# Late query heads stored to DRAM and taken up again during attention: rotary steps, table reload and the turn schedule of the last projection group

A Trainium2 kernel in Tile, reviewed for correctness before it was run.

## The reference

~~~python
import jax, jax.numpy as jnp
from jax import lax
import numpy as np
D_MODEL = 1024
BATCH = 1
SEQ = 1024
DEPTH = 1
CTX_LEN = 256
GRID_W = 64
D_CONV = 1024
CONV_W = 3
N_Q_HEADS = 8
N_KV_HEADS = 2
HEAD_DIM = 128
GROUP = N_Q_HEADS // N_KV_HEADS
ROPE_THETA = 10000.0
D_FF = 2816
Q_BLOCK = 128
EPS = 1e-6
N_MOD = 9
Q_W = N_Q_HEADS * HEAD_DIM
KV_W = N_KV_HEADS * HEAD_DIM
PIECE_WIDTHS = (D_CONV, D_CONV, D_CONV, Q_W, KV_W, KV_W, 2 * D_MODEL)
D_IN = int(sum(PIECE_WIDTHS))
SPLITS = tuple(int(s) for s in np.cumsum(PIECE_WIDTHS)[:-1])
kernel_name = "hybrid_shortconv_gqa_macaron_dit_layer"
def rms_norm(x, g):
    xf = x.astype(jnp.float32)
    y = xf * lax.rsqrt(jnp.mean(xf * xf, axis=-1, keepdims=True) + EPS)
    return (y * g.astype(jnp.float32)).astype(x.dtype)
def modulate(h, shift, scale):
    return h * (1.0 + scale) + shift
def swiglu(h, w_in, w_out):
    a, b = jnp.split(h @ w_in, 2, axis=-1)
    return (jax.nn.silu(a) * b) @ w_out
def axial_rope_tables(n_tokens):
    rows = n_tokens // GRID_W
    row = jnp.repeat(jnp.arange(rows), GRID_W).astype(jnp.float32)
    col = jnp.tile(jnp.arange(GRID_W), rows).astype(jnp.float32)
    n_freq = HEAD_DIM // 4
    inv = ROPE_THETA ** (-jnp.arange(n_freq, dtype=jnp.float32) / n_freq)
    ang = jnp.stack([row[:, None] * inv, col[:, None] * inv], axis=1)
    return jnp.cos(ang), jnp.sin(ang)
def apply_axial_rope(x, cos, sin):
    xs = x.reshape(x.shape[:3] + (2, 2, HEAD_DIM // 4))
    x1, x2 = xs[..., 0, :], xs[..., 1, :]
    c = cos[None, :, None].astype(x.dtype)
    s = sin[None, :, None].astype(x.dtype)
    out = jnp.stack([x1 * c - x2 * s, x2 * c + x1 * s], axis=-2)
    return out.reshape(x.shape)
def short_conv(u, w):
    L = u.shape[1]
    pad = CONV_W // 2
    up = jnp.pad(u, ((0, 0), (pad, pad), (0, 0)))
    y = up[:, 0:L] * w[0]
    for j in range(1, CONV_W):
        y = y + up[:, j:j + L] * w[j]
    return y
def conv_branch(bg, cg, vc, conv_w):
    return bg * short_conv(cg * vc, conv_w)
def gqa_attend(q, k, v):
    s = jnp.einsum('btkgd,blkd->bkgtl', q, k, preferred_element_type=jnp.float32) * (HEAD_DIM ** -0.5)
    p = jax.nn.softmax(s, axis=-1).astype(v.dtype)
    return jnp.einsum('bkgtl,blkd->btkgd', p, v)
def latent_attention(q_lat, k_all, v_all):
    B, S = q_lat.shape[:2]
    nblk = S // Q_BLOCK
    qb = q_lat.reshape(B, nblk, Q_BLOCK, N_KV_HEADS, GROUP, HEAD_DIM).swapaxes(0, 1)
    ob = lax.map(lambda qi: gqa_attend(qi, k_all, v_all), qb)
    return ob.swapaxes(0, 1).reshape(B, S, Q_W)
def split_heads(q, k, v, q_g, k_g):
    B, L = q.shape[:2]
    q = rms_norm(q.reshape(B, L, N_Q_HEADS, HEAD_DIM), q_g)
    k = rms_norm(k.reshape(B, L, N_KV_HEADS, HEAD_DIM), k_g)
    v = v.reshape(B, L, N_KV_HEADS, HEAD_DIM)
    return q, k, v
def merge_branches(y_conv, o_attn, gate_logits, w_bc, w_ba, w_out):
    g_conv, g_attn = jnp.split(jax.nn.sigmoid(gate_logits), 2, axis=-1)
    return (g_conv * (y_conv @ w_bc) + g_attn * (o_attn @ w_ba)) @ w_out
def setup_inputs(seed: int = 0) -> dict:
    key = jax.random.key(seed)
    ks = jax.random.split(key, 24)
    def nrm(k, shape, scale):
        return jax.random.normal(k, shape, jnp.float32) * scale
    def gain(k, shape):
        return 1.0 + 0.1 * jax.random.normal(k, shape, jnp.float32)
    L = DEPTH
    return {
        "x": nrm(ks[0], (BATCH, SEQ, D_MODEL), 1.0),
        "c": nrm(ks[1], (BATCH, D_MODEL), 1.0),
        "ctx": nrm(ks[2], (BATCH, CTX_LEN, D_MODEL), 1.0),
        "c_ctx": nrm(ks[3], (D_MODEL,), 1.0),
        "w_mod": nrm(ks[4], (L, D_MODEL, N_MOD * D_MODEL), 0.5 * D_MODEL ** -0.5),
        "b_mod": nrm(ks[5], (L, N_MOD * D_MODEL), 0.02),
        "norm1_g": gain(ks[6], (L, D_MODEL)),
        "norm2_g": gain(ks[7], (L, D_MODEL)),
        "norm3_g": gain(ks[8], (L, D_MODEL)),
        "ffn1_w_in": nrm(ks[9], (L, D_MODEL, 2 * D_FF), D_MODEL ** -0.5),
        "ffn1_w_out": nrm(ks[10], (L, D_FF, D_MODEL), D_FF ** -0.5),
        "w_in": nrm(ks[11], (L, D_MODEL, D_IN), D_MODEL ** -0.5),
        "conv_w": nrm(ks[12], (L, CONV_W, D_CONV), CONV_W ** -0.5),
        "q_norm_g": gain(ks[13], (L, HEAD_DIM)),
        "k_norm_g": gain(ks[14], (L, HEAD_DIM)),
        "w_branch_conv": nrm(ks[15], (L, D_CONV, D_MODEL), D_CONV ** -0.5),
        "w_branch_attn": nrm(ks[16], (L, Q_W, D_MODEL), Q_W ** -0.5),
        "w_out": nrm(ks[17], (L, D_MODEL, D_MODEL), D_MODEL ** -0.5),
        "ffn2_w_in": nrm(ks[18], (L, D_MODEL, 2 * D_FF), D_MODEL ** -0.5),
        "ffn2_w_out": nrm(ks[19], (L, D_FF, D_MODEL), D_FF ** -0.5),
        "final_g": gain(ks[20], (D_MODEL,)),
    }
def reference(x, c, ctx, c_ctx, w_mod, b_mod, norm1_g, norm2_g, norm3_g,
              ffn1_w_in, ffn1_w_out, w_in, conv_w, q_norm_g, k_norm_g,
              w_branch_conv, w_branch_attn, w_out, ffn2_w_in, ffn2_w_out, final_g):
    B, S, _ = x.shape
    cos, sin = axial_rope_tables(S)
    cx = ctx
    for layer in range(DEPTH):
        last = layer == DEPTH - 1
        mod_lat = (jax.nn.silu(c) @ w_mod[layer] + b_mod[layer])[:, None, :]
        mod_ctx = (jax.nn.silu(c_ctx) @ w_mod[layer] + b_mod[layer])[None, None, :]
        ml = jnp.split(mod_lat, N_MOD, axis=-1)
        mc = jnp.split(mod_ctx, N_MOD, axis=-1)
        x = x + 0.5 * ml[2] * swiglu(modulate(rms_norm(x, norm1_g[layer]), ml[0], ml[1]),
                                      ffn1_w_in[layer], ffn1_w_out[layer])
        cx = cx + 0.5 * mc[2] * swiglu(modulate(rms_norm(cx, norm1_g[layer]), mc[0], mc[1]),
                                        ffn1_w_in[layer], ffn1_w_out[layer])
        hx = modulate(rms_norm(x, norm2_g[layer]), ml[3], ml[4])
        hc = modulate(rms_norm(cx, norm2_g[layer]), mc[3], mc[4])
        bg_l, cg_l, vc_l, q_l, k_l, v_l, gt_l = jnp.split(hx @ w_in[layer], SPLITS, axis=-1)
        bg_c, cg_c, vc_c, q_c, k_c, v_c, gt_c = jnp.split(hc @ w_in[layer], SPLITS, axis=-1)
        y_conv_l = conv_branch(bg_l, cg_l, vc_l, conv_w[layer])
        q_l, k_l, v_l = split_heads(q_l, k_l, v_l, q_norm_g[layer], k_norm_g[layer])
        q_c, k_c, v_c = split_heads(q_c, k_c, v_c, q_norm_g[layer], k_norm_g[layer])
        q_l = apply_axial_rope(q_l, cos, sin)
        k_l = apply_axial_rope(k_l, cos, sin)
        k_all = jnp.concatenate([k_c, k_l], axis=1)
        v_all = jnp.concatenate([v_c, v_l], axis=1)
        o_l = latent_attention(q_l, k_all, v_all)
        x = x + ml[5] * merge_branches(y_conv_l, o_l, gt_l, w_branch_conv[layer],
                                       w_branch_attn[layer], w_out[layer])
        if not last:
            y_conv_c = conv_branch(bg_c, cg_c, vc_c, conv_w[layer])
            o_c = gqa_attend(q_c.reshape(B, cx.shape[1], N_KV_HEADS, GROUP, HEAD_DIM), k_c, v_c)
            o_c = o_c.reshape(B, cx.shape[1], Q_W)
            cx = cx + mc[5] * merge_branches(y_conv_c, o_c, gt_c, w_branch_conv[layer],
                                             w_branch_attn[layer], w_out[layer])
            cx = cx + 0.5 * mc[8] * swiglu(modulate(rms_norm(cx, norm3_g[layer]), mc[6], mc[7]),
                                            ffn2_w_in[layer], ffn2_w_out[layer])
        x = x + 0.5 * ml[8] * swiglu(modulate(rms_norm(x, norm3_g[layer]), ml[6], ml[7]),
                                      ffn2_w_in[layer], ffn2_w_out[layer])
    return rms_norm(x, final_g)
_drawn_inputs = setup_inputs
def setup_inputs(seed=0):
    import zlib
    import numpy as np
    out = dict(_drawn_inputs(seed))
    spreads = {}
    factors = {'ctx': 8.0,
     'c_ctx': 5.192,
     'b_mod': 2.722,
     'norm1_g': 3.453,
     'norm3_g': 4.015,
     'q_norm_g': 8.0,
     'k_norm_g': 8.0}
    for name, (base, spread) in spreads.items():
        noise = np.random.default_rng([zlib.crc32(name.encode()), seed]).standard_normal(out[name].shape)
        drawn = base * np.exp(spread * noise) if base else spread * noise
        out[name] = __import__('jax').numpy.asarray(drawn.astype(out[name].dtype))
    for name, factor in factors.items():
        out[name] = (out[name] * factor).astype(out[name].dtype)
    return out
~~~

## The kernel before

This version passed the check below.

Parts that the change does not touch are left out, as marked.

~~~python
import math
from contextlib import ExitStack
import concourse.bass as bass
import concourse.tile as tile
from concourse import mybir
from concourse._compat import with_exitstack
from concourse.masks import make_identity
F32 = mybir.dt.float32
F32R = mybir.dt.float32r
I32 = mybir.dt.int32
AF = mybir.ActivationFunctionType
ALU = mybir.AluOpType
AX = mybir.AxisListType
PSUM = bass.MemoryType.PSUM
DRAM = bass.MemoryType.DRAM
P = 128
D = 1024
KD = D // P
L = 1024
CT = 256
FF = 2816
NH = FF // P
HD = 128
NQ = 8
NKV = 2
EPS = 1e-6
SCALE = HD ** -0.5
D_IN = 6656
O_BG, O_CG, O_VC, O_Q, O_K, O_V, O_GC, O_GA = 0, 1024, 2048, 3072, 4096, 4352, 4608, 5632
C0, C1, CC = ("l", 0, 512), ("l", 512, 512), ("c", 0, CT)
A_BUFS = 38
W_BUFS = 4
AHEAD = 3
FILLS = (24,) + 4 * (11,) + 11 * (10,)
SIDE_FROM = 12
STEPS = (0, 4, 4, 4, 4, 4, 4, 4, 4, 4, 4, 3, 13)
WAIT = 4
AH1, HALVES, WH = 12, 8, (4, 5, 6, 7, 12, 13, 14, 15, 20, 21, 22, 23)
RESIDENT, AH2, AH3 = 2, 9, 12
SLOT = 1024
LAG = 4
# ... lines 42 to 68 left out
):
# ... lines 70 to 82 left out
    const = ctx.enter_context(tc.tile_pool(name="const", bufs=1))
    apool = ctx.enter_context(tc.tile_pool(name="apool", bufs=A_BUFS))
    wpool = ctx.enter_context(tc.tile_pool(name="wpool", bufs=5))
    tpool = ctx.enter_context(tc.tile_pool(name="tpool", bufs=11))
    spool = ctx.enter_context(tc.tile_pool(name="spool", bufs=4))
    psum = ctx.enter_context(tc.tile_pool(name="psum", bufs=4, space=PSUM))
    dram = ctx.enter_context(tc.tile_pool(name="dram", bufs=1, space=DRAM))
    n_tiles = [0]
    def uniq(s):
        n_tiles[0] += 1
        return f"{s}_{n_tiles[0]}"
    def atile(name, shape=(P, SLOT), dt=F32):
        return apool.tile(list(shape), dt, tag="A", name=uniq(name))
    def ttile(name, n=512, dt=F32):
        t = tpool.tile([P, 512], dt, tag="t", name=uniq(name))
        return t[:, :n]
    def small(name, n, dt=F32):
        return spool.tile([P, n], dt, tag=f"s{n}_{name}", name=uniq(name))
    def ps_s(n=512):
        return psum.tile([P, 512], F32, tag="s", name=uniq("ps"), bufs=5)[:, :n]
    def ps_t(n=512):
        return psum.tile([P, 512], F32, tag="t", name=uniq("pt"), bufs=2)[:, :n]
    def ps_o(n=512):
        return psum.tile([P, 512], F32, tag="o", name=uniq("po"), bufs=1)[:, :n]
# ... lines 107 to 110 left out
    def transpose(out, in_, pinned=False):
        n = in_.shape[0]
        inst = pe.transpose(out, in_, ident[:n, :n])
        if pinned or in_order[0]:
            tc.keep_in_program_order(inst)
    def load(out, in_, pinned=False):
        inst = sp.dma_start(out=out, in_=in_)
        if pinned:
            tc.keep_in_program_order(inst)
    ident = const.tile([P, P], F32, name="ident")
    make_identity(nc, ident[:])
    ones = const.tile([P, 1], F32, name="ones")
# ... lines 123 to 125 left out
    same4 = const.tile([P, P], F32, name="same4")
    dve.tensor_copy(out=same4[:].rearrange("p (g i) -> p g i", i=32), in_=same[:, None, :].to_broadcast([P, 4, 32]))
    cols = const.tile([P, P], F32, name="cols")
    bcol = const.tile([P, 72], F32, name="bcol")
# ... lines 130 to 147 left out
    silu_c = const.tile([P, 16], F32, name="silu_c")
    act.activation(out=silu_c[:], in_=cols[:, :16], func=AF.Silu)
    modl = const.tile([P, 72], F32, name="modl")
    modc = const.tile([P, 40], F32, name="modc")
# ... lines 152 to 163 left out
    def load_w(src, shape, lo_eng=None, pinned=False):
        raw = wpool.tile([P, SLOT], F32, tag="raw", name=uniq("raw"), bufs=3)
        hi = wpool.tile([P, SLOT], F32R, tag="wh", name=uniq("wh"), bufs=W_BUFS)
        lo = wpool.tile([P, SLOT], F32R, tag="wl", name=uniq("wl"), bufs=W_BUFS)
# ... lines 168 to 222 left out
    def bcast(y, n):
# ... lines 224 to 226 left out
        return pr
    def later_mod(m, halves=(0, 1), streams=None):
        if streams is None:
            streams = (0, 1) if m < 5 else (0,)
# ... lines 231 to 317 left out
    def norm_gain(name, m, gname):
        g = {}
        for s in "l" if m >= 5 else "lc":
            g[s] = const.tile([P, 8], F32, name=f"{name}_{s}")
# ... lines 322 to 329 left out
    def half_gate(name, m):
        g = {}
        for s, mod in (("l", modl), ("c", modc)):
            if s == "c" and m >= 5:
                continue
            t = const.tile([P, 8], F32, name=f"{name}_{s}")
# ... lines 336 to 392 left out
    def out_pieces(w, js, spare=False):
        ws = {}
        for j in js:
            t = atile("raw") if spare else wpool.tile([P, SLOT], F32, tag="raw", name=uniq("raw"), bufs=3)
            load(t[:], w[j * P : (j + 1) * P, :])
            for half in range(2):
                wt = wpool.tile([P, 2, 512], F32R, tag="wh", name=uniq("wo"), bufs=W_BUFS)
# ... lines 400 to 402 left out
    class Winograd:
# ... lines 404 to 419 left out
        def norm0(self, in_place=False):
# ... lines 421 to 435 left out
            yield
        def square(self, d, ch=C1, pinned=False):
            accs, n = self.accs.setdefault(ch, []), self.n_squares.get(ch, 0)
            sq = ttile("sq" if n else "sq_acc")
# ... lines 440 to 473 left out
        def cols(self, src, spare=False):
            t = atile("raw") if spare else wpool.tile([P, SLOT], F32, tag="raw", name=uniq("raw"), bufs=3)
            load(t[:].rearrange("p (k n) -> p k n", n=P), src.rearrange("(k p) n -> p k n", p=P))
            return t[:, :512], t[:, 512:]
        def part(self, src, tag="wl"):
            t = wpool.tile([P, 2, 512], F32R, tag=tag, name=uniq(tag), bufs=W_BUFS)
            split(src, t[:, 0], t[:, 1], self.lo_eng)
            return t
        def lefts(self, pairs, side_from):
            cols = self.cols
            def two_halves(a, b, half):
                t = wpool.tile([P, SLOT], F32, tag="raw", name=uniq("raw"), bufs=3)
# ... lines 486 to 547 left out
        def product(self, i, ps=None):
# ... lines 549 to 554 left out
            return ps
        def first(self):
            u, c = ttile("u"), ttile("c")
            act.copy(out=u, in_=self.product(1))
            dve.tensor_add(out=c, in0=u, in1=self.product(2))
            return u, c
        def start(self, norm):
            n, m, ts = self.n_ahead, 2, []
            for j in range(0, n, m):
                for i in range(j, min(j + m, n)):
                    t = wpool.tile([P, 2, 512], F32, tag="wh", name=uniq("uc"), bufs=W_BUFS)
# ... lines 566 to 581 left out
        def put_aside(self, t):
            ucd = dram.tile([P, 2, 512], F32, name=uniq("ucd"))
# ... lines 584 to 758 left out
    def row_products(w, rows, add, after=lambda i, k: None, halves=False):
# ... lines 760 to 764 left out
        def part_of_w(*kmlr):
            t = wpool.tile([P, 2, 512], F32, tag="raw", name=uniq("raw"), bufs=3)[:, : kmlr[1]]
# ... lines 767 to 770 left out
        def parts(src, where):
            if where == "t":
                t = ttile("rh", dt=F32R), ttile("rl", dt=F32R)
            else:
                if where == "kept":
                    t = atile("kept", (P, 2, 512), F32R)
                else:
                    t = wpool.tile([P, 2, 512], F32R, tag=where, name=uniq(where), bufs=W_BUFS)
# ... lines 779 to 783 left out
        def fetches(i, g):
# ... lines 785 to 788 left out
            elif i == 1:
                rows.fetch(0, 0, g + 5)
                rows.fetch(0, 1, g + 2)
        def sums(i, g):
            n = len(groups)
            if i == 2 and g >= 2 or i == 1 and g < 2:
# ... lines 795 to 891 left out
    xd = dram.tile([KD, P, L], F32, name="xd")
# ... lines 893 to 922 left out
    gain1 = {s: const.tile([P, 8], F32, name=f"gain1_{s}") for s in "lc"}
# ... lines 924 to 1035 left out
    for i in range(7):
# ... lines 1037 to 1041 left out
        for ch in (C0, C1):
            for k in range(2 * i, 2 * i + 2) if i < 4 else ():
                sp.dma_start(out=xd[k, :, ch[1] : ch[1] + 512], in_=xs(k, ch))
        strict[0] = False
    ssc = small("rs_a", 2)
# ... lines 1047 to 1049 left out
    run(norm1, 1)
    half1.late = norm1
    run(turn_tokens(CC, tx))
    load_vectors(1, [
# ... lines 1054 to 1056 left out
    cxd = dram.tile([2, P, 4 * CT], F32, name="cxd")
    cad = dram.tile([2, P, 4 * CT], F32, name="cad")
    hd = dram.tile([NH, P, L], F32, name="hd")
    zd = dram.tile([KD, P, L], F32, name="zd")
    yd = dram.tile([KD, P, L], F32, name="yd")
    gcd = dram.tile([KD, P, L], F32, name="gcd")
    gad = dram.tile([KD, P, L], F32, name="gad")
    for i in range(2):
        sp.dma_start(out=cxd[i], in_=xc.t[i][:].rearrange("p a b -> p (a b)"))
    hc = Context("h1ch", F32R), Context("h1cl", F32R)
    normc = modulated_norm(xc, *hc, CC, gain1, mods, 0, yc)
# ... lines 1068 to 1077 left out
    def side(j, bank=ps_o):
        pc = bank()
        def do(i, w):
            if i not in (0, 1, 2, 4):
                return
            dst, k0 = pc[:, :CT] if i in (1, 2) else pc[:, CT:], 4 * (i in (2, 4))
            for k in range(4):
                wh, wl = (w[:, v, k * P : (k + 1) * P] for v in range(2))
                xh, xl = hc[0](k0 + k), hc[1](k0 + k)
                matmul(dst, wh, xh, start=k0 + k == 0, stop=False)
                matmul(dst, wh, xl, start=False, stop=False)
                matmul(dst, wl, xh, start=False, stop=k0 + k == 7)
            if i == 4:
                if j % 2 == 0:
# ... lines 1092 to 1098 left out
    def spill(a, b, j, ch):
        act.activation(out=a, in_=a, func=AF.Silu)
        dve.tensor_mul(out=a, in0=a, in1=b)
        sp.dma_start(out=hd[j, :, ch[1] : ch[1] + 512], in_=a)
    c_acc = Context("cacc")
    def context_rows(j):
        raws = []
        for i in (j - 1, j):
            t = atile("raw")
            load(t[:], ffn1_w_out[0, i * P : (i + 1) * P, :])
            raws.append(t)
        return raws
    def context_parts(j, raws):
        ws = {}
        for i, t in zip((j - 1, j), raws):
            for half in range(2):
                wt = wpool.tile([P, 2, 512], F32R, tag="wh", name=uniq("wo"), bufs=W_BUFS)
# ... lines 1116 to 1138 left out
    for j in range(NH):
# ... lines 1140 to 1144 left out
        spill(c, b, j, C0)
        spill(*half1.third(u, v), j, C1)
        run(steps, STEPS[min(j, len(STEPS) - 1)])
        if j == SIDE_FROM - 1:
            for i in range(SIDE_FROM):
# ... lines 1150 to 1166 left out
    def context_residual():
        context_last(ps_o)
        for i in range(2):
            sp.dma_start(out=cad[i], in_=c_acc.t[i][:].rearrange("p a b -> p (a b)"))
        yield
        for d in range(0, KD, 2):
            t, a = ttile("cx"), ttile("ca")
            of = lambda x: x[d // 4, :, (d % 4) * CT : (d % 4 + 2) * CT]
            sp.dma_start(out=a, in_=of(cad))
            sp.dma_start(out=t, in_=of(cxd))
            for e in range(2):
                ae, te = (x[:, e * CT : (e + 1) * CT] for x in (a, t))
                dve.scalar_tensor_tensor(
                    out=te, in0=ae, scalar=gate1["c"][:, d + e : d + e + 1], in1=te, op0=ALU.mult, op1=ALU.add
                )
            sp.dma_start(out=of(cxd), in_=t)
            yield
    wi = w_in[0]
# ... lines 1185 to 1198 left out
    cx_steps = context_residual()
    residual = {(2, 4): (C0, 0), (1, 6): (C0, 4), (6, 2): (C1, 0), (5, 2): (C1, 4)}
    def after1(i, k):
        def done(ds, ch):
            for d in ds:
                sp.dma_start(out=xd[d, :, ch[1] : ch[1] + 512], in_=xs(d, ch))
                mix.square(d, ch)
        if (i, k) in residual:
            ch, d0 = residual[i, k]
            for d in range(d0, d0 + 4):
                sp.dma_start(out=xs(d, ch), in_=xd[d, :, ch[1] : ch[1] + 512])
        if (i, k) == (5, 0):
            gain2.update(norm_gain("gain2", 3, "g2"))
# ... lines 1212 to 1216 left out
        if k == NH // 2:
            if i == 7:
                done(range(4, KD), C0)
                run(norms2, 1)
                done(range(4, KD), C1)
            elif i == 3:
                done(range(4), C1)
        if i == 3 and k in (2, 6):
            run(norms2, 5)
# ... lines 1226 to 1230 left out
    for i in range(2):
        sp.dma_start(out=xc.t[i][:].rearrange("p a b -> p (a b)"), in_=cxd[i])
    normc2 = modulated_norm(xc, h_ctx[0], h_ctx[1], CC, gain2, mods, 3)
    def mixed():
        u, a0 = mix.next_first()
        v, b0 = mix.second(u)
        a1, b1 = mix.third(u, v)
        return (C0, a0, b0), (C1, a1, b1)
    def gate(dst, j, ch, g):
        act.activation(out=g, in_=g, func=AF.Sigmoid)
        sp.dma_start(out=dst[j, :, ch[1] : ch[1] + 512], in_=g)
    rope_t = []
    hgt = ttile("hg")
    hg = hgt[:, : 2 * HD].rearrange("p (a b) -> p a b", a=2)
    q_sums, q_half = (hgt[:, 2 * HD + i * 64 : 2 * HD + (i + 1) * 64] for i in range(2))
    q_scale = const.tile([P, 64], F32, name="qscale")
    k_sums, k_half, k_scale = (hgt[:, 3 * HD + i * 16 : 3 * HD + (i + 1) * 16] for i in range(3))
# ... lines 1248 to 1251 left out
    def rope_tables(g):
        for i, t in enumerate(rope_t):
            sp.dma_start(out=t[:], in_=rope[i])
        pool.tensor_mul(out=rope_t[0][:], in0=rope_t[0][:], in1=hg[:, None, g].to_broadcast([P, KD, HD]))
        halves = lambda t: t.rearrange("p t (a b f) -> p t a b f", a=2, b=2)
        for half in range(2):
            for a in range(2):
                sn = halves(rope_t[1][:])[:, :, a, half]
                gain = halves(hg[:, None, g])[:, :, a, 1 - half]
                pool.tensor_mul(out=sn, in0=sn, in1=gain.to_broadcast([P, KD, 32]))
    rope_d = dram.tile([2, P, KD, HD], F32, name="roped")
    def all_tables(g):
        if not g:
            rope_t.extend(atile("rope", (P, KD, HD)) for _ in range(2))
        rope_tables(g)
        if not g:
            for i, t in enumerate(rope_t):
                sp.dma_start(out=rope_d[i], in_=t[:])
    for i in range(KD):
        u = atile("u")
        for ch, cg, vc in mixed():
            dve.tensor_mul(out=u[:, ch[1] : ch[1] + 512], in0=cg, in1=vc)
        run(normc2, 2)
        if i > 5:
            all_tables(i - 6)
        if i > 2:
            run(late_steps, 4)
        for ch, bg, gc in mixed():
            if i > 2:
                run(late_steps, 5)
            gate(gcd, i, ch, gc)
            o = ch[1]
            y = ttile("y")
            dve.tensor_scalar(out=y, in0=u[:, o : o + 512], scalar1=col("w1", i), scalar2=None, op0=ALU.mult)
            for j in (0, 2):
                a, b = max(o, 1 - j), min(o + 512, L + 1 - j)
                ya = y[:, a - o : b - o]
                dve.scalar_tensor_tensor(
                    out=ya, in0=u[:, a + j - 1 : b + j - 1], scalar=col(f"w{j}", i), in1=ya, op0=ALU.mult, op1=ALU.add
                )
            dve.tensor_mul(out=y, in0=y, in1=bg)
            sp.dma_start(out=yd[i, :, o : o + 512], in_=y)
        if i % 2:
            for ch, g0, g1 in mixed():
                gate(gad, i - 1, ch, g0)
                gate(gad, i, ch, g1)
    def query_tables():
        for i, t in enumerate(rope_t):
            sp.dma_start(out=t[:], in_=rope_d[i])
    def q_scales(h0):
        scales(*(x[:, 8 * h0 : 8 * h0 + 32] for x in (q_scale, q_half, q_sums)))
    def scales(y, t, a):
        dve.tensor_scalar(out=a, in0=a, scalar1=HD * EPS, scalar2=None, op0=ALU.add)
        rsqrt_into(y, t, a)
    turn_banks = [ps_t, ps_o]
    def heads2(xs, ch, g, dst, sums=None, scale=None, fine=False):
        s, o, n = ch
        nt = n // P
        sq = ttile("hsq")
        ss = small("ss", 2 * nt)[:] if sums is None else sums
        tile_of = lambda h, t: xs[:, h, t * HD : (t + 1) * HD]
        part = lambda a: a.rearrange("p (c b f) -> p c b f", b=2, f=32)
        table = lambda i: rope_t[i][:, o // P : o // P + nt].rearrange("p t d -> p (t d)")
        for h in range(2):
            for t in range(nt):
                act.activation(
                    out=sq[:, t * HD : (t + 1) * HD], in_=tile_of(h, t),
                    func=AF.Square, accum_out=ss[:, nt * h + t : nt * h + t + 1],
                )
            if fine and not h:
                yield
        yield
        if s == "c":
            a = small("ssa", 2 * nt)
            dve.tensor_scalar(out=a[:], in0=ss, scalar1=HD * EPS, scalar2=None, op0=ALU.add)
            scale = rsqrt_cols(a[:], 2 * nt)
        else:
            for h in range(2):
                sw, xh = ttile("hsw"), xs[:, h]
                for half in range(2):
                    dve.tensor_mul(
                        out=part(sw)[:, :, half], in0=part(xh)[:, :, 1 - half], in1=part(table(1))[:, :, half],
                    )
                if fine:
                    yield
                dve.tensor_mul(out=xh, in0=xh, in1=table(0))
                if fine:
                    yield
                dve.tensor_add(out=xh, in0=xh, in1=sw)
                if h == 0:
                    yield
        yield
        if scale is not None:
            for h in range(2):
                for t in range(nt):
                    xi, yi = tile_of(h, t), scale[:, nt * h + t : nt * h + t + 1]
                    if s == "c":
                        dve.scalar_tensor_tensor(out=xi, in0=xi, scalar=yi, in1=hg[:, g], op0=ALU.mult, op1=ALU.mult)
                    else:
                        act.activation(out=xi, in_=xi, func=AF.Copy, scale=yi)
            yield
        for h in range(2):
            pt = turn_banks[h](n)
            for t in range(nt):
                transpose(pt[:, t * P : (t + 1) * P], tile_of(h, t), pinned=True)
            dst(h, pt)
            if fine and not h:
                yield
        yield
    by_tokens = lambda a: a.rearrange("p (t h d) -> p t h d", h=2, d=HD)
    by_heads = lambda a: a.rearrange("p h (t d) -> p t h d", d=HD)
    v_ctx, k_ctx = atile("vc", (P, 4, 256), F32R), atile("kc", (P, 4, CT), F32R)
    k_lat, v_lat = [], {}
    qd = dram.tile([NQ, P, L], F32, name="qd")
    kd, vd = (dram.tile([2, 2, P, L], F32, name=name) for name in ("kd", "vd"))
# ... lines 1367 to 1386 left out
    act.copy(out=by_heads(kx), in_=by_tokens(context_256(load_256(O_K))))
    kx = heads2(kx, CC, 1, lambda h, pt: split(pt, k_ctx[:, 2 * h], k_ctx[:, 2 * h + 1]))
    def v_tile(kt):
        if kt < 2:
            return v_ctx[:, kt], v_ctx[:, 2 + kt]
        return tuple(t[:, (kt - 2) % 4] for t in v_lat[(kt - 2) // 4])
    class TokenPairs:
        def __init__(self, groups):
            self.source, self.ready = self.rights(groups), []
        def part(self, src, negate=False):
            t = wpool.tile([P, 2, 512], F32R, tag="wl", name=uniq("tw"), bufs=W_BUFS)
            if negate:
                act.activation(out=t[:, 0], in_=src, func=AF.Copy, scale=-1.0)
                dve.scalar_tensor_tensor(
                    out=t[:, 1], in0=src, scalar=-1.0, in1=t[:, 0].bitcast(F32), op0=ALU.mult, op1=ALU.subtract
# ... lines 1402 to 1405 left out
        def rows(self, o, h, tag, bufs):
            t = wpool.tile([P, SLOT], F32, tag=tag, name=uniq("raw"), bufs=bufs)
            for half in range(2):
                r = (4 * half + 2 * h) * P
                load(
                    t[:, half * 512 : (half + 1) * 512].rearrange("p (k n) -> p k n", n=256),
                    wi[r : r + 256, o : o + 256].rearrange("(k p) n -> p k n", p=P),
# ... lines 1413 to 1441 left out
        def prefetch(self, n):
            while len(self.ready) < n:
                w = next(self.source, None)
                if w is None:
                    break
                self.ready.append(w)
        def product(self, i, banks, first):
            self.prefetch(4)
            ws = [self.ready.pop(0) for _ in range(2)]
            for t in range(4):
                out = banks[t // 2][:, t % 2 * 256 : (t % 2 + 1) * 256]
                for k in range(4):
                    r, w = mix.r[i][k], ws[k // 2]
                    rh, rl = (r[:, v, t * P : (t + 1) * P] for v in range(2))
                    wh, wl = (w[:, v, k % 2 * 256 : (k % 2 + 1) * 256] for v in range(2))
                    begins = first and t % 2 == 0 and k == 0
                    matmul(out, rh, wh, start=begins, stop=False, pinned=first, on=True)
                    matmul(out, rh, wl, start=False, stop=False, pinned=first, on=True)
                    matmul(out, rl, wh, start=False, stop=k == 3, pinned=first, on=True)
        def group(self, done, after=lambda i: None, plain=()):
            ps2 = lambda: [ps_s() for _ in range(2)]
            x = ps2()
            kept = {}
# ... lines 1465 to 1473 left out
            def result(block, name, w):
                t = kept[name]
                if w is not None:
                    for g in range(2):
                        tv, wv = views(block[0], t, w, g)
# ... lines 1479 to 1481 left out
            keep("u0", 0)
            after(1)
            w = ps2()
            self.product(2, w, True)
            result((0, C0), "u0", w)
            after(2)
            self.product(6, x, False)
            keep("u", 0)
            after(6)
            self.product(7, x, False)
            keep("v", 1)
            after(7)
            self.product(4, x, False)
            keep("c", 1)
            result((1, C0), "c", None)
            after(4)
            w = ps2()
            self.product(5, w, True)
            result((1, C1), "v", w)
            after(5)
            self.product(3, w, False)
            result((0, C1), "u", w)
            after(3)
    run(late_steps)
    def turn_later(steps, *when):
        if when[0] == 0:
            run(steps, 1)
        turning.append([0, when, steps])
    qkv = TokenPairs([(O_V, O_K), (O_Q, O_Q + 256), (O_Q + 512, O_Q + 768)])
    qkv.prefetch(4)
    turning = []
    turn_later(kx, 0, 3, 4, 5)
    def heads_done(h0, block, ch, xb, when=(0, 1, 1, LAG)):
        def dst(h, pt):
            hd, o = h0 + 2 * block + h, ch[1]
            t = ttile("q")
            act.copy(out=t, in_=pt)
            sp.dma_start(out=qd[hd, :, o : o + 512], in_=t)
        i = 8 * (h0 + 2 * block + ch[1] // 512)
        turn_later(heads2(xb, ch, 0, dst, q_sums[:, i : i + 8], fine=len(when) > 4), *when)
    def kv_done(block, ch, xb):
        o = ch[1]
        def dst(h, pt):
            parts = [ttile("k", dt=F32R) for _ in range(2)]
            split(pt, *parts)
            for v, t in enumerate(parts):
                sp.dma_start(out=kd[h, v, :, o : o + 512], in_=t.bitcast(F32))
        if block:
            i = o // 64
            steps = heads2(xb, ch, 1, dst, k_sums[:, i : i + 8], k_scale[:, i : i + 8])
            turn_later(steps, *((0, 1, 1, 3, 5) if o else (0, 1, 1, 4, 5)))
        else:
            for g in range(2):
                vh, vl = ttile("vh", dt=F32R), xb[:, g].bitcast(F32R)
                split(xb[:, g], vh, vl)
                for v, t in enumerate((vh.bitcast(F32), xb[:, g])):
                    sp.dma_start(out=vd[o // 512, v, :, g * 512 : (g + 1) * 512], in_=t)
    def fetch_parts(name, src):
        parts = [atile(name, dt=F32R) for _ in range(2)]
        for v, t in enumerate(parts):
            load(t[:].bitcast(F32), src[v])
        return parts
    def fetch_keys(h):
        k_lat.append(fetch_parts("kl", kd[h]))
    def fetch_values(c):
        v_lat[c] = [t[:].rearrange("p (t n) -> p t n", t=4) for t in fetch_parts("v", vd[c])]
    def turns(i=None):
        for t in turning:
            t[0] += 1
            run(t[2], t[1].count(t[0]))
        turning[:] = [t for t in turning if t[0] < t[1][-1]]
    def kv_turns(i):
        if i == 3:
            scales(k_scale, k_half, k_sums)
        turns()
    queries, o_parts = {}, {}
    def fetch_query(n, lo_eng=None):
        hd, ch = n % NQ, (C0, C1)[n // NQ]
        o_parts[hd, ch] = t = atile("o", (P, 2, 512), F32R)
        raw = t[:, 1].bitcast(F32)
        load(raw, qd[hd, :, ch[1] : ch[1] + 512])
        qs = queries[hd, ch] = [ttile("qs", dt=F32R) for _ in range(2)]
        split(raw, *qs, lo_eng)
# ... lines 1565 to 1567 left out
    def weight_steps(j, lo_eng=None, w=None, pinned=True):
        raw = wpool.tile([P, SLOT], F32, tag="raw", name=uniq("raw"), bufs=3)
        v = lambda t: t[:].rearrange("p (k n) -> p k n", k=KD)
        load(v(raw), (w_bc[0] if w is None else w)[:, j * P : (j + 1) * P].rearrange("(k p) n -> p k n", p=P))
        yield
        hi, lo = (wpool.tile([P, SLOT], F32R, tag="wl", name=uniq("wc"), bufs=W_BUFS) for _ in range(2))
        if not pinned:
            split(raw[:], hi[:], lo[:], lo_eng)
        else:
            for a in (0, 512):
# ... lines 1578 to 1581 left out
                (lo_eng or dve).tensor_sub(out=l, in0=r, in1=h.bitcast(F32))
                if not a:
                    yield
        w_conv[j] = v(hi), v(lo)
    side_w, side_y = [], []
    def side_steps(k):
        if k in (1, 4) and side_w:
            run(side_w[0], 1)
        if k in (2, 6) and side_y:
            run(side_y[0], 1)
    def input_steps():
        ready = []
        for k in range(KD + 1):
            if k < KD:
                t = atile("y", (P, 2, 512), F32R)
                load(t[:, 1].bitcast(F32), yd[k, :, C1[1] : C1[1] + 512])
                ready.append(t)
            if k:
                t = ready.pop(0)
                raw = t[:, 1].bitcast(F32)
                strict[0] = True
                act.copy(out=t[:, 0], in_=raw)
                strict[0] = False
                dve.tensor_sub(out=t[:, 1], in0=raw, in1=t[:, 0].bitcast(F32))
                ys.setdefault(C1, []).append(t)
            yield
    def conv_inputs(ch, ks=range(KD), lo_eng=None):
        ys.setdefault(ch, []).extend(load_parts("y", yd[k, :, ch[1] : ch[1] + 512], lo_eng=lo_eng) for k in ks)
    def last_turns(i):
        turns()
        if i == 1:
            q_scales(0)
        if i in (2, 6):
            fetch_keys((2, 6).index(i))
        if i in (7, 4):
            fetch_values((7, 4).index(i))
        if i in (7, 4, 5, 3):
            ks = 2 * (7, 4, 5, 3).index(i)
            conv_inputs(C0, (ks, ks + 1))
        if i == 5:
            fetch_query(0)
            conv_weights(0)
    in_halves = lambda first, start: tuple(first + start + h for h in (0, 1, 2, 3, 4, 5, 6, 7, 9, 10))
    late_turns = {
        (0, C0): (0, 1, 1, LAG), (1, C0): in_halves(4, 1), (1, C1): in_halves(3, 9), (0, C1): in_halves(2, 17),
    }
    qkv.group(kv_done, kv_turns, plain=(0,))
    query_tables()
    qkv.group(lambda block, ch, xb: heads_done(0, block, ch, xb), turns)
    qkv.group(lambda block, ch, xb: heads_done(4, block, ch, xb, late_turns[block, ch]), last_turns)
    turn_banks[1] = ps_t
    conv_weights(1)
    def conv_out(ch, j):
        w, o = w_conv.pop(j), ch[1]
        ps, g = (ps_o if ch == C0 and j in (0, 2) else ps_s)(), ttile("g")
        sp.dma_start(out=g, in_=gcd[j, :, o : o + 512])
        terms = [(w[0][:, k], w[1][:, k], ys[ch][k][:, 0], ys[ch][k][:, 1]) for k in range(KD)]
        for k in range(KD - 1):
            mm3(ps, terms, k, k + 1)
            side_steps(k)
            yield
        mm3(ps, terms, KD - 1)
        dve.tensor_mul(out=g, in0=g, in1=ps)
        sp.dma_start(out=zd[j, :, o : o + 512], in_=g)
        yield
    class Unit:
        def __init__(self, hd, ch):
            self.hd, self.ch, self.g = hd, ch, hd // (NQ // NKV)
        def begin(self):
            self.pc = atile("pc", (P, 4, CT))
            self.pl, self.parts, self.qs = [], {}, queries.pop((self.hd, self.ch))
            self.rsum = small("rsum", 4)
        def start(self, qt):
            self.parts[qt] = self.scores(qt)
            return self.parts[qt]
        def scores(self, qt):
            g = self.g
            qh, ql = (t[:, qt * P : (qt + 1) * P] for t in self.qs)
            m3, nm, rs = small("m3", 3), small("nm", 1), small("rs", 3)
            pl, parts, bank = atile("pl"), [], []
            self.pl.append(pl)
            def keys(n, k, dst):
                bank.append(ps_s())
                ps = bank[-1][:, :n]
                mm3(ps, [(qh, ql, *k)])
                dve.reduce_max(out=m3[:, len(parts) : len(parts) + 1], in_=ps, axis=AX.X)
                parts.append((dst, ps))
            keys(512, [t[:, :512] for t in k_lat[g]], pl[:, :512])
            yield
# ... lines 1671 to 1676 left out
            dve.tensor_mul(out=nm[:], in0=top, in1=y)
            for j, (dst, ps) in enumerate(parts):
                act.activation(out=dst, in_=ps, func=AF.Exp, bias=nm[:], scale=y, accum_out=rs[:, j : j + 1])
            dve.reduce_sum(out=self.rsum[:, qt : qt + 1], in_=rs[:], axis=AX.X)
            yield
        def turn(self, kt):
# ... lines 1683 to 1686 left out
            pts = wpool.tile([P, 2, 512], F32R, tag="wh", name=uniq("pts"), bufs=W_BUFS)
# ... lines 1688 to 1707 left out
    def seconds():
# ... lines 1709 to 1714 left out
        for u in units:
            for kt in range(10):
                turned.append((u, kt, u.turn(kt)))
                if len(turned) > AHEAD:
                    value()
                yield
        while turned:
            value()
            yield
    merged = OutColumns([tuple(w_out[0][:, d * P : (d + 1) * P] for d in (e, e + 1)) for e in range(0, KD, 2)])
    def merge(j, ch, given=True):
        w, o = w_conv.pop(j, None) or load_cols(w_ba[0], j * P), ch[1]
        ga, z = ttile("ga"), ttile("z")
        sp.dma_start(out=ga, in_=gad[j, :, o : o + 512])
        sp.dma_start(out=z, in_=zd[j, :, o : o + 512])
        ps = ps_s()
        terms = [
# ... lines 1732 to 1744 left out
    def fillers():
        items = [(conv_out, C0, w_bc[0])] * KD + [(conv_out, C1, w_bc[0])] * KD + [(merge, C0, w_ba[0])] * KD
        ahead = []
        for n, (make, ch, _) in enumerate(items):
            j = n % KD
            side_w[:] = ahead
            ahead = []
            if n + 2 < len(items):
                ahead.append(weight_steps((n + 2) % KD, pool if n > 4 else None, items[n + 2][2]))
                run(ahead[0], 1)
            if n == 3:
                side_y.append(input_steps())
            yield from conv_out(ch, j) if make is conv_out else merge(j, ch, given=False)
    units = [Unit(hd, ch) for ch in (C0, C1) for hd in range(NQ)]
    rest, fill = seconds(), fillers()
    in_order[0] = True
    for n, u in enumerate(units):
        u.begin()
        steps = FILLS[n]
        for half in range(8):
            if turning:
                turns()
            if n == 3 and half == 4:
                q_scales(4)
            if half == 5 and n < len(units) - 1:
                fetch_query(n + 1, pool)
            run(u.parts[half // 2] if half % 2 else u.start(half // 2), 1)
# ... lines 1772 to 1787 left out
    for j in (0, 4, 1, 5, 2, 6, 3):
        run(merge(j, C1))
    merged.prefetch(2)
    run(merge(7, C1, given=False))
    fast = Winograd(xs, gain3["l"], modl, 6, column_pairs(ffn2_w_in[0], ffn_offsets), ahead=AH3)
    first = fast.norm0()
    def add2(d, ch, t):
        dve.scalar_tensor_tensor(
            out=xs(d, ch), in0=t, scalar=modl[:, 40 + d : 41 + d], in1=xs(d, ch), op0=ALU.mult, op1=ALU.add
        )
        fast.square(d, ch, ch == C1)
    def residuals(ch, ds):
        for d in ds:
            load(xs(d, ch), xd[d, :, ch[1] : ch[1] + 512])
    firsts = merged.firsts()
    run(firsts, 2)
    merged.given(3, 1, C1)
    residuals(C0, (0, 1, 4, 5))
    run(firsts)
    residuals(C0, (2, 3, 6, 7))
    for j in range(4):
        add2(2 * j, C0, merged.uc[j][1])
        add2(2 * j + 1, C0, merged.seconds(j))
        if j == 1:
            residuals(C1, range(KD))
    merged.prefetch(8)
    fast.prefetch(2)
    strict[0] = True
    for j in (0, 2):
        merged.fifth(j)
        run(first, 1)
        merged.fifth(j + 1)
        run(first, 1)
        if j:
            fast.prefetch(3)
        merged.last(j)
        run(first, 2)
        merged.last(j + 1)
        run(first, 2)
    run(first)
    fast.prefetch(4)
    strict[0] = False
    for j in range(4):
        for i in range(2):
            add2(2 * j + i, C1, merged.uc[j][i])
    gf = atile("gf")
    load(gf[:], final_g.partition_broadcast(P))
    spare_banks = [0]
    def turned(ch, half, j, ks=range(4), pt=None):
        if pt is None:
            spare_banks[0] += 1
            pt = (ps_t, ps_t, ps_o)[spare_banks[0] % 3]()
# ... lines 1840 to 1845 left out
    def mean_rsqrt(accs, n):
# ... lines 1847 to 1850 left out
        return rsqrt_cols(a[:], n)
    def final(ch, halves=(0, 1)):
        s, o, n = ch
        nt = n // P
        ots, ss = [], small("fin_ss", 2 * nt)
        for half in halves:
            for j in range(nt):
                if len(ots) < nt:
                    ots.append(atile("ot"))
                pt = turned(ch, half, j)
# ... lines 1861 to 1865 left out
        for j, ot in enumerate(ots):
            act.activation(out=ot[:], in_=ot[:], func=AF.Copy, scale=rstd[:, j : j + 1])
            sp.dma_start(out=out[0, o + j * P : o + (j + 1) * P, :], in_=ot[:])
            yield
    def last_final(ch):
# ... lines 1871 to 1925 left out
_INS = [
# ... lines 1927 to 1930 left out
_OUTS = [((1, 1024, 1024), "float32")]
# ... lines 1932 to 1942 left out
def kernel(**inputs):
# ... lines 1944 to 1950 left out
    for name in _INS:
        a = _np.ascontiguousarray(inputs[name])
        arrays[f"in_{name}_dram"] = a
        args.append(nc.dram_tensor(f"in_{name}_dram", a.shape, _mybir.dt.from_np(a.dtype), kind="ExternalInput").ap())
    a = _rope_tables()
    arrays["in_rope_dram"] = a
    args.append(nc.dram_tensor("in_rope_dram", a.shape, _mybir.dt.from_np(a.dtype), kind="ExternalInput").ap())
    for i, (shape, dtype) in enumerate(_OUTS):
        dt = _mybir.dt.from_np(_np.dtype(dtype))
        args.append(nc.dram_tensor(f"out_{i}_dram", shape, dt, kind="ExternalOutput").ap())
# ... lines 1961 to 1966 left out
~~~

## The change

The last query group leaves heads 4 to 7 of the second token half in SBUF long before attention needs them, and holds the rotary tables for them too. The change computes only the sums of squares early, stores the raw heads to a DRAM tile, and frees those slots and the tables during the first attention units. Much later, after the first half's convolution inputs are gone, each pair of heads is loaded again with its slice of the query tables from `rope_d`. It is then rotated, transposed and written to `qd` in time for its unit.

~~~diff
--- before.py
+++ after.py
@@ -1303,24 +1303,32 @@
     def scales(y, t, a):
         dve.tensor_scalar(out=a, in0=a, scalar1=HD * EPS, scalar2=None, op0=ALU.add)
         rsqrt_into(y, t, a)
     turn_banks = [ps_t, ps_o]
-    def heads2(xs, ch, g, dst, sums=None, scale=None, fine=False):
+    def heads2(xs, ch, g, dst, sums=None, scale=None, fine=False, away=None):
         s, o, n = ch
         nt = n // P
         sq = ttile("hsq")
         ss = small("ss", 2 * nt)[:] if sums is None else sums
         tile_of = lambda h, t: xs[:, h, t * HD : (t + 1) * HD]
         part = lambda a: a.rearrange("p (c b f) -> p c b f", b=2, f=32)
-        table = lambda i: rope_t[i][:, o // P : o // P + nt].rearrange("p t d -> p (t d)")
+        ropes = None
+        table = lambda i: ropes[:, i] if ropes else rope_t[i][:, o // P : o // P + nt].rearrange("p t d -> p (t d)")
         for h in range(2):
             for t in range(nt):
                 act.activation(
                     out=sq[:, t * HD : (t + 1) * HD], in_=tile_of(h, t),
                     func=AF.Square, accum_out=ss[:, nt * h + t : nt * h + t + 1],
                 )
             if fine and not h:
                 yield
+        if away is not None:
+            sp.dma_start(out=away, in_=xs[:])
+            yield
+            xs, ropes = atile("late", (P, 2, 512)), atile("ropes", (P, 2, 512))
+            load(xs[:], away)
+            for i in range(2):
+                load(ropes[:, i], rope_d[i, :, o // P : o // P + nt].rearrange("p t d -> p (t d)"))
         yield
         if s == "c":
             a = small("ssa", 2 * nt)
             dve.tensor_scalar(out=a[:], in0=ss, scalar1=HD * EPS, scalar2=None, op0=ALU.add)
@@ -1517,9 +1525,12 @@
             t = ttile("q")
             act.copy(out=t, in_=pt)
             sp.dma_start(out=qd[hd, :, o : o + 512], in_=t)
         i = 8 * (h0 + 2 * block + ch[1] // 512)
-        turn_later(heads2(xb, ch, 0, dst, q_sums[:, i : i + 8], fine=len(when) > 4), *when)
+        fine, away = len(when) > 4, None
+        if len(when) > 10:
+            away = dram.tile([P, 2, 512], F32, name=uniq("away"))[:]
+        turn_later(heads2(xb, ch, 0, dst, q_sums[:, i : i + 8], fine=fine, away=away), *when)
     def kv_done(block, ch, xb):
         o = ch[1]
         def dst(h, pt):
             parts = [ttile("k", dt=F32R) for _ in range(2)]
@@ -1620,11 +1631,14 @@
             conv_inputs(C0, (ks, ks + 1))
         if i == 5:
             fetch_query(0)
             conv_weights(0)
-    in_halves = lambda first, start: tuple(first + start + h for h in (0, 1, 2, 3, 4, 5, 6, 7, 9, 10))
+    at_halves = lambda first, *halves: tuple(first + 1 + h for h in halves)
     late_turns = {
-        (0, C0): (0, 1, 1, LAG), (1, C0): in_halves(4, 1), (1, C1): in_halves(3, 9), (0, C1): in_halves(2, 17),
+        (0, C0): (0, 1, 1, LAG),
+        (1, C0): at_halves(4, 0, 1, 2, 3, 4, 5, 6, 7, 9, 10),
+        (1, C1): at_halves(3, 2, 3, 42, 44, 45, 46, 50, 51, 52, 58, 59),
+        (0, C1): at_halves(2, 6, 7, 62, 64, 65, 66, 70, 71, 72, 78, 79),
     }
     qkv.group(kv_done, kv_turns, plain=(0,))
     query_tables()
     qkv.group(lambda block, ch, xb: heads_done(0, block, ch, xb), turns)
~~~

## The check

The check is the build for the chip, then a run in the instruction-level simulator with its race detector on. The run must end, and the outputs must be finite and agree with the reference within bounds. The ways it can end:

A. it passes
B. a data race: two accesses to the same memory (SBUF, PSUM or DRAM) that nothing orders, a PSUM bank conflict among them
C. a semaphore race: a wait that different increments can meet, or an increment or clear that is not ordered with a wait and can change what the wait sees
D. deadlock or hang: instructions wait on each other for ever, whether the build finds the cycle, the simulator stops, or the run times out
E. NaN or inf turns up in an output or on the way
F. wrong values: finite, but they differ from the reference by more than the check allows
G. a read of memory that was never written or still holds another tile's data, or an access out of bounds
H. the build refuses the kernel: no space, an operand or instruction that the hardware rules do not allow, or a check of the builder such as low-precision accumulation
I. the chip stops the program with an error

## The review, before the run

**Step counts.** With `fine` and `away` set, `heads2` yields eleven times:
- after the first squares, after the store, and after the loads;
- three times for head 0 and twice for head 1;
- once after the rotation, and after each of the two transposes.

`at_halves(3, 2, 3, 42, ...)` and `at_halves(2, 6, 7, 62, ...)` have eleven entries each. `at_halves(4, 0, ..., 7, 9, 10)` has ten, so `len(when) > 10` is false and `(1, C0)` keeps its ten-yield path on the old turns. No step is left unrun when `turns` drops an entry.

**When the steps fall.** At half 0 of unit 0 the counter equals `first`, so an argument h runs at half h + 1.
- `(1, C1)`: squares at halves 3 and 4, load at 43, rotation at 45 to 53, transposes at 59 and 60.
- `(0, C1)`: squares at 7 and 8, load at 63, rotation at 65 to 73, transposes at 79 and 80.

**Deadlines.** `q_scales(4)` runs at unit 3 half 4, which is half 28, after every square. Heads 4 and 5 of C1 are units 12 and 13; the first is fetched at half 93, and `qd` is written at 79 and 80. Heads 6 and 7 of C1 are units 14 and 15. All are in time.

**Table contents.** `rope_d` is filled only under `if not g`, so it holds the query tables and the key tables never overwrite it. `rope_d[i, :, 4:8]` merges to 512 contiguous elements, the same data that `rope_t[i][:, 4:8]` gave.

**Closures.** `tile_of` and `table` read `xs` and `ropes` when called, so they see the new tiles. `if ropes` tests a tile's truth value; that is odd style, but safe unless the class defines its own length or truth.

**DRAM ordering.** The store to `away`, the later load, and the loads of `rope_d` use DRAM tiles that Tile tracks, as `qd` and `kd` already are. The Trainium skill's DMA page says that one queue does not order a read after a write, only the completion semaphore does; Tile emits that wait. `uniq("away")` gives each store its own tile, as `put_aside` does.

**A slots, 38 (least trusted).** W is the working set of `pl` and `pc` tiles.

Base load before the change:
- End of unit 3: ten key and value tiles, 16 `y`, five `o`, so 31 + W.
- End of unit 2: ten, 13 `y`, four `o`, two rope tables and one head tile, so 30 + W.

New late load:
- Half 43: ten, eight `y` (C0's are done near step 64 in unit 4), six `o`, two, so 26 + W.
- Half 63: 10 + 8 + 9 + 2 = 29 + W.
- Half 71: 10 + 8 + 10 + 2 = 30 + W.
- Half 79: `ropes` is free after the multiply at 72, so 10 + 8 + 11 + 1 = 30 + W.

The new load never exceeds the 31 + W that already built. The two late pairs do not overlap, since the first ends at half 60 and the second loads at 63. The early halves need fewer slots than before. Hidden lines of the attention loop could hold more A tiles, which keeps some risk of deadlock.

**t slots, 11.** At halves 45 to 80 the visible holders are up to four `qs`, one or two `g`, one `sw` and one `q`. `hgt` is no longer needed after half 28. In unit 0 the extra `sq` tiles still leave room.

**PSUM.** Both transposes take `ps_t`, as before, since `turn_banks[1] = ps_t`. They stay pinned, so the order against `turn` is the program's, and each bank is emptied by `act.copy`.

**Legality and numerics.** The transfers are F32 to F32 on SP, without a cast. `late` and `ropes` are 4 KB per partition, one A slot each. Every byte read has been written, and a DRAM round trip is exact, so the values do not change.

Chances: A 87%, B 1%, C 1%, D 6%, E 0.5%, F 1.5%, G 1%, H 1.5%, I 0.5%.

Forecast: A.

## The result

The version passed the check.

## An earlier try

An earlier version of this change deadlocked:

~~~text
DeadlockException: Deadlock detected!
Tile raw_2450_14621 (needed by I-14622, InstDMACopy from kernel.py::77) is waiting for a slot of tag 'raw' of pool 'wpool' (bufs=3); all of that tag's slots are held by raw_2304_13953, raw_2351_14165, raw_2405_14398.
Tile pl_2344_14136 (needed by I-14203, InstActivation from kernel.py::77) is waiting for a slot of tag 'A' of pool 'apool' (bufs=38); all of that tag's slots are held by c_2176_13338, kc_2010_11693, kl_2156_13134, kl_2157_13135, kl_2165_13211, kl_2166_13212, o_2191_13435, o_2234_13656, o_2289_13887, o_2357_14185, pc_2316_14014, pl_2257_13761, pl_2269_13801, pl_2281_13855, pl_2300_13936, pl_2321_14019, pl_2332_14074, rope_1905_11067, rope_1906_11068, u_2160_13192, v_2169_13269, v_2170_13272, v_2171_13273, v_2181_13357, v_2182_13358, vc_2009_11692, y_2172_13276, y_2173_13280, y_2183_13361, y_218 [cut]
Tile ps_2377_14268 (needed by I-14269, InstMatmult from kernel.py::77) is waiting for a slot of tag 's' of pool 'psum' (bufs=5); all of that tag's slots are held by ps_2345_14137, ps_2352_14167, ps_2360_14191, ps_2371_14236, ps_2376_14263.
[cut]
~~~

From that version to this one:

~~~diff
--- before.py
+++ after.py
@@ -1298,34 +1298,42 @@
     def query_tables():
         for i, t in enumerate(rope_t):
             sp.dma_start(out=t[:], in_=rope_d[i])
     def q_scales(h0):
         scales(*(x[:, 8 * h0 : 8 * h0 + 32] for x in (q_scale, q_half, q_sums)))
     def scales(y, t, a):
         dve.tensor_scalar(out=a, in0=a, scalar1=HD * EPS, scalar2=None, op0=ALU.add)
         rsqrt_into(y, t, a)
     turn_banks = [ps_t, ps_o]
-    def heads2(xs, ch, g, dst, sums=None, scale=None, fine=False):
+    def heads2(xs, ch, g, dst, sums=None, scale=None, fine=False, away=None):
         s, o, n = ch
         nt = n // P
         sq = ttile("hsq")
         ss = small("ss", 2 * nt)[:] if sums is None else sums
         tile_of = lambda h, t: xs[:, h, t * HD : (t + 1) * HD]
         part = lambda a: a.rearrange("p (c b f) -> p c b f", b=2, f=32)
-        table = lambda i: rope_t[i][:, o // P : o // P + nt].rearrange("p t d -> p (t d)")
+        ropes = None
+        table = lambda i: ropes[:, i] if ropes else rope_t[i][:, o // P : o // P + nt].rearrange("p t d -> p (t d)")
         for h in range(2):
             for t in range(nt):
                 act.activation(
                     out=sq[:, t * HD : (t + 1) * HD], in_=tile_of(h, t),
                     func=AF.Square, accum_out=ss[:, nt * h + t : nt * h + t + 1],
                 )
             if fine and not h:
                 yield
+        if away is not None:
+            sp.dma_start(out=away, in_=xs[:])
+            yield
+            xs, ropes = atile("late", (P, 2, 512)), atile("ropes", (P, 2, 512))
+            load(xs[:], away)
+            for i in range(2):
+                load(ropes[:, i], rope_d[i, :, o // P : o // P + nt].rearrange("p t d -> p (t d)"))
         yield
         if s == "c":
             a = small("ssa", 2 * nt)
             dve.tensor_scalar(out=a[:], in0=ss, scalar1=HD * EPS, scalar2=None, op0=ALU.add)
             scale = rsqrt_cols(a[:], 2 * nt)
         else:
             for h in range(2):
                 sw, xh = ttile("hsw"), xs[:, h]
                 for half in range(2):
@@ -1512,19 +1520,22 @@
     turning = []
     turn_later(kx, 0, 3, 4, 5)
     def heads_done(h0, block, ch, xb, when=(0, 1, 1, LAG)):
         def dst(h, pt):
             hd, o = h0 + 2 * block + h, ch[1]
             t = ttile("q")
             act.copy(out=t, in_=pt)
             sp.dma_start(out=qd[hd, :, o : o + 512], in_=t)
         i = 8 * (h0 + 2 * block + ch[1] // 512)
-        turn_later(heads2(xb, ch, 0, dst, q_sums[:, i : i + 8], fine=len(when) > 4), *when)
+        fine, away = len(when) > 4, None
+        if len(when) > 10:
+            away = dram.tile([P, 2, 512], F32, name=uniq("away"))[:]
+        turn_later(heads2(xb, ch, 0, dst, q_sums[:, i : i + 8], fine=fine, away=away), *when)
     def kv_done(block, ch, xb):
         o = ch[1]
         def dst(h, pt):
             parts = [ttile("k", dt=F32R) for _ in range(2)]
             split(pt, *parts)
             for v, t in enumerate(parts):
                 sp.dma_start(out=kd[h, v, :, o : o + 512], in_=t.bitcast(F32))
         if block:
             i = o // 64
@@ -1618,21 +1629,21 @@
         if i in (7, 4, 5, 3):
             ks = 2 * (7, 4, 5, 3).index(i)
             conv_inputs(C0, (ks, ks + 1))
         if i == 5:
             fetch_query(0)
             conv_weights(0)
     at_halves = lambda first, *halves: tuple(first + 1 + h for h in halves)
     late_turns = {
         (0, C0): (0, 1, 1, LAG),
-        (1, C0): at_halves(4, 0, 1, 4, 5, 6, 12, 13, 14, 22, 23),
-        (1, C1): at_halves(3, 2, 3, 28, 29, 30, 36, 37, 38, 43, 44),
-        (0, C1): at_halves(2, 6, 7, 49, 50, 51, 57, 58, 59, 68, 69),
+        (1, C0): at_halves(4, 0, 1, 2, 3, 4, 5, 6, 7, 9, 10),
+        (1, C1): at_halves(3, 2, 3, 42, 44, 45, 46, 50, 51, 52, 58, 59),
+        (0, C1): at_halves(2, 6, 7, 62, 64, 65, 66, 70, 71, 72, 78, 79),
     }
     qkv.group(kv_done, kv_turns, plain=(0,))
     query_tables()
     qkv.group(lambda block, ch, xb: heads_done(0, block, ch, xb), turns)
     qkv.group(lambda block, ch, xb: heads_done(4, block, ch, xb, late_turns[block, ch]), last_turns)
     turn_banks[1] = ps_t
     conv_weights(1)
     def conv_out(ch, j):
         w, o = w_conv.pop(j), ch[1]
~~~

## Which parts matter

Each of these was run through the same check:

- the change without its part at lines 1314 to 1314 (from `table = lambda i: rope_t[i][:, o // P : o // P + nt].rearrange("p t d `) of the kernel before: deadlocked ("DeadlockException: Deadlock detected! / Tile o_2430_14509 (needed by I-14510, InstDMACopy from kernel.py::77) is waiting for a slot of tag 'A' of pool 'apool' (bufs=38); all of that tag's slots are held by kc_2010_11693, kl_2156_13134, kl_2157_13135, kl_2165_13211, kl_2166_13212, o_2192_13436, o_2236_13661, o_2295_13909, o_2363_14205, pc_2386_14321, pl_2327_14039, pl_2338_14094, pl_2350_14156, pl_2376_14255, pl_2391_14326, pl_2403_14385, rope_1905_11067, rope_1906_11068, v_2170_13272, v_2171_13273, v_2181_13357, v_2182_13358, vc_2009_11692, y_2172_13276,")
- the change without its part at lines 1323 to 1323 (from `yield`) of the kernel before: deadlocked ("DeadlockException: Deadlock detected! / Tile y_2372_14246 (needed by I-14247, InstDMACopy from kernel.py::77) is waiting for a slot of tag 'A' of pool 'apool' (bufs=38); all of that tag's slots are held by kc_2010_11693, kl_2156_13134, kl_2157_13135, kl_2165_13211, kl_2166_13212, o_2192_13436, o_2236_13660, o_2295_13907, o_2363_14203, pc_2322_14032, pl_2260_13768, pl_2274_13816, pl_2288_13878, pl_2306_13955, pl_2327_14037, pl_2338_14092, pl_2350_14154, rope_1905_11067, rope_1906_11068, u_2160_13192, v_2169_13269, v_2170_13272, v_2171_13273, v_2181_13357,")

## Why

The pressure point is the A tag with 38 slots, and three deadlocks show which holders had to go.

**Earlier try.** It spread the same `heads2` over later halves with no store to DRAM and no reloaded tables. The waiter earliest in code, among those printed, is `pl_2344`, first written at I-14203. Counting the `o` tiles: `o_2191` is `fetch_query(0)`, `o_2234` and `o_2289` come from half 5 of units 0 and 1, and `o_2357` from half 5 of unit 2. I-14203 follows `o_2357` and is the Exp of the third block of unit 2, half 21 overall.

The holders named include `c_2176`, `u_2160`, `v_2169`, `rope_1905` and `rope_1906`. By position among the `kl` and `v` tiles, the first three are the kept head tiles of the last group. Their remaining readers come after the waiter: `c` was transposed at halves 23 and 24, `v` rotated from 29 and `u` from 50. Those transposes are pinned, so on the PE they cannot move ahead of pinned work coded before them.

In this version `(1, C0)` has its old turns back and ends at half 11. The other two tiles need only the squares and `sp.dma_start(out=away, in_=xs[:])`, at halves 4 and 8.

**Without the new `table` line.** The heads still went away: no `u_2160`, `v_2169` or `c` tile is among the holders. But `table` read `rope_t`, so both rope tiles stayed. The waiter `o_2430` is the fifth `o` tile, fetched in unit 3 at half 5, half 29 overall. The late rotation comes from half 45 on, later in code.

That rotation also needs `late`, an A tile first written after `o_2430`. So `o_2430` waits for a slot, the ropes wait for the rotation, and the rotation waits behind `o_2430`.

The list leaves little room. Named are 23 tiles up to `vc`: ten keys and values, four `o`, two ropes, one `pc` and six `pl`. If the rest of the sorted list is all `y`, 15 are held. Without the ropes, the fifth `o` and a sixteenth `y` bring the total to exactly 38 at the same `pc` and `pl` load. The rope slots alone decide.

**Without the block at the `yield`.** `u_2160`, `v_2169` and both ropes are held while `y_2372` waits. It is numbered after `o_2363`, the half 5 fetch of unit 2, and the heads' transposes lie much later in code. The block left out holds both the store and the reload, so this run had neither and does not tell the two apart.

**The truth test.** `ropes[:, i] if ropes else rope_t[i]...` depends on a tile being truthy. Had it been false, the table would again have read `rope_t`, as in the run without the new `table` line.

**Late slots.** `late` and `ropes` come at halves 43 and 63. The eight C0 `y` tiles end with the 64th filler step; `FILLS` sums to 57 over units 0 to 3 and 68 with unit 4, if each unit spends its number (those lines are left out). The first pair ends at half 60, before the second loads. Loading much earlier is the likely slip; not run.

**Values.** `rope_d` is written only under `if not g`, so it keeps the query tables. The slice `o // P : o // P + nt` is the one `rope_t` used. All squares are done by half 8, before `q_scales(4)` at half 28. The eleven yields match the eleven entries, and `qd` is written at halves 59 and 60, and 79 and 80, before the fetches from half 93 on. With one entry missing, `len(when) > 10` would be false, and the pair would take the ten-yield path with neither store nor reload; not run.

**Not settled.** How many A slots are free at halves 43 to 80, and whether other turns would also fit, no run shows.

## On a chip

The Trainium skill's DMA page says that a DMA reading what an earlier DMA wrote is ordered only by the first one's completion semaphore, so the reload of `away` rests on the wait that Tile emits; the pass supports that wait in simulation only. Whether the late loads arrive early enough not to stall the attention units on a chip rests on nothing shown.

## The review in hindsight

The forecast was right, and the deciding step was the slot table: "The new load never exceeds the 31 + W that already built." It charged the old version with the ropes and a head tile at the end of unit 2, and let them go in the new one before the `y` tiles peak. The runs with a part left out fail in that region when the ropes, or the ropes and heads, stay.

One real weakness is that W was never given a number. One `pc` and six `pl` tiles are held in the run where `o_2430` waits, which would make 31 + W equal 38, the whole pool. The comparison with the old load was sound, but it hid that the peak has no spare slot at that count.

The remark that `if ropes` is "safe unless the class defines its own length or truth" left the point open. A false value would have kept `rope_t` alive, which the run without the new `table` line shows to be a deadlock.

## What to carry to other kernels

When work is moved later, list every tile its remaining steps still read, shared tables included, and count those slots at the peak in between. Freeing the data while keeping the tables deadlocked here, as did keeping both. Give the working set a number, because a pool that looks roomy can be exactly full. A store to DRAM and a reload help only if no late reader still names the old tile.
